# A change to a kernel

A Trainium2 kernel in raw Bass. Each change is traced through the code before it is run; then its result is given, and at the end why.

## The inputs

From the reference program:

~~~python
D_MODEL = 1024
BATCH = 1
SEQ = 1024
DEPTH = 2
CHUNK = 64
N_EVEN = (DEPTH + 1) // 2
N_ODD = DEPTH // 2
A_HEADS = 8
A_KV_HEADS = 2
A_HEAD_DIM = 64
A_WINDOW = 128
A_WIN_CHUNKS = A_WINDOW // CHUNK
ROPE_THETA = 10000.0
B_HEADS = 4
B_HEAD_DIM = 128
B_CONV = 4
NORM_EPS = 1e-6
C_WIDTH = D_MODEL
C_HEADS = 4
C_BLOCK = C_WIDTH // C_HEADS
C_CONV = 4
C_EXP = 8.0
N_GROUPS = 4
EXPERTS_PER_GROUP = 8
N_EXPERTS = N_GROUPS * EXPERTS_PER_GROUP
TOP_K_INNER = 2
D_EXPERT = 512
MOE_BLOCK = 128
DN_ALPHA = (2.0 * DEPTH) ** 0.25
DN_BETA = (8.0 * DEPTH) ** -0.25
LN_EPS = 1e-5
A_Q = A_HEADS * A_HEAD_DIM
A_KV = A_KV_HEADS * A_HEAD_DIM
B_W = B_HEADS * B_HEAD_DIM
HYB_IN = A_Q + 2 * A_KV + 4 * B_W + 2 * B_HEADS
HYB_MIX = A_Q + B_W
HYB_SPLITS = [A_Q, A_Q + A_KV, A_Q + 2 * A_KV, A_Q + 2 * A_KV + 3 * B_W,
              A_Q + 2 * A_KV + 4 * B_W, A_Q + 2 * A_KV + 4 * B_W + B_HEADS]
kernel_name = "hybrid_swa_deltanet_rglru_hmoe"
F32 = jnp.float32
~~~

The reference program's inputs, by name, type and shape:

~~~text
x: float32 [1, 1024, 1024]
positions: int32 [1, 1024]
hyb_w_in: float32 [1, 1024, 2824]
hyb_sinks: float32 [1, 8]
hyb_conv_w: float32 [1, 4, 1536]
hyb_a_log: float32 [1, 4]
hyb_dt_bias: float32 [1, 4]
hyb_norm_g: float32 [1, 128]
hyb_w_out: float32 [1, 1024, 1024]
rec_w_in: float32 [1, 1024, 2048]
rec_conv_w: float32 [1, 4, 1024]
rec_conv_b: float32 [1, 1024]
rec_w_a: float32 [1, 4, 256, 256]
rec_b_a: float32 [1, 1024]
rec_w_x: float32 [1, 4, 256, 256]
rec_b_x: float32 [1, 1024]
rec_lambda: float32 [1, 1024]
rec_w_out: float32 [1, 1024, 1024]
moe_rg_w: float32 [2, 1024, 4]
moe_rg_b: float32 [2, 4]
moe_re_w: float32 [2, 1024, 32]
moe_re_b: float32 [2, 32]
moe_w_gate: float32 [2, 32, 1024, 512]
moe_w_up: float32 [2, 32, 1024, 512]
moe_w_down: float32 [2, 32, 512, 1024]
ln_g: float32 [2, 2, 1024]
ln_b: float32 [2, 2, 1024]
~~~

## The kernel

This version passes the check below. Parts that the changes do not touch are left out, as marked.

~~~python
from contextlib import ExitStack
import numpy as np
import concourse.bass as bass
from concourse import mybir
from concourse.alu_op_type import AluOpType as ALU
ACT = mybir.ActivationFunctionType
F32 = mybir.dt.float32
F32R = mybir.dt.float32r
I32 = mybir.dt.int32
BF16 = mybir.dt.bfloat16
AX = mybir.AxisListType.X
P = 128
SEQ = 1024
# ... lines 14 to 19 left out
CONV = 4
# ... lines 21 to 24 left out
EXPERTS = GROUPS * PER_GROUP
ROUTES = GROUPS + EXPERTS
F = 512
FC = F // P
OVERFLOW = 18
TABLE = EXPERTS + OVERFLOW + 2
BLOCKS = EXPERTS + 2 * OVERFLOW + 2
STATIC, LIGHT = 4, 14
L = P // 2
NOBODY = 1 << 20
PIECE = 2048
RAW, EARLY, SPLIT = 6, 3, 4
# ... lines 37 to 42 left out
    return sum(kind in kinds for kind in KIND[:n])
C_ID, C_UTRI, C_USTRICT, C_ONES = 0, P, 2 * P, 3 * P
C_AMASK = 4 * P
C_IOTA = C_AMASK + P
C_INV = C_IOTA + P
# ... lines 48 to 54 stand in the diff
    c = np.zeros((P, N_CONST), np.float32)
    p = np.arange(P)
    i, j = p[:, None], p[None, :]
    c[:, C_ID:C_ID + P] = i == j
    c[:, C_UTRI:C_UTRI + P] = i <= j
# ... lines 60 to 65 left out
    c[:, C_INV] = np.where(p % A_HD < half, -1.0, 1.0) * inv[p % half]
    for t in range(2 * NT):
        c[:, C_TOKEN + 3 * t] = t * P
        c[:, C_TOKEN + 3 * t + 1] = p + 1
        c[:, C_TOKEN + 3 * t + 2] = t % NT * P
# ... lines 71 to 76 stand in the diff
        self.eng, self.sem, self.base, self.n = eng, sem, base, 0
    def link(self, ins):
        self.n += 1
        ins.then_inc(self.sem, 1)
        self.eng.wait_ge(self.sem, self.base + self.n)
def program(nc, a, out):
    ctx = ExitStack()
    with ctx:
        def sb(name, shape, dt=F32, scope=ctx):
            return scope.enter_context(nc.sbuf_tensor(name, shape, dt))
# ... lines 87 to 91 left out
        def sem(name):
            stage_sems.append(nc.alloc_semaphore(name))
            return stage_sems[-1]
# ... lines 95 to 100 left out
        ps = ctx.enter_context(nc.psum_tensor("ps", [P, 8, HALF], F32))
# ... lines 102 to 105 left out
        cst = sb("cst", [P, N_CONST])
# ... lines 107 to 111 left out
        m = Machine(nc, a, sb, sb_both, sem, ps, h, h_r, hT, hT_r, hT_b, cst, rows, gates, src_idx, dst_idx, ctl, h_dram, y_dram)
# ... lines 113 to 119 left out
        for layer in range(2):
# ... lines 121 to 128 left out
            with experts:
                raw = sb(f"raw{layer}", [P, EARLY, PIECE], scope=experts)
                landed = [sem(f"landed{layer}{slot}") for slot in range(RAW)]
                route = Route(m, layer, experts)
# ... lines 133 to 135 left out
class Machine:
    def __init__(self, nc, a, sb, sb_both, sem, ps, h, h_r, hT, hT_r, hT_b, cst, rows, gates, src_idx, dst_idx, ctl, h_dram, y_dram):
        self.nc, self.a, self.sb, self.sem = nc, a, sb, sem
        self.sb_both, self.h_r, self.hT_r, self.hT_b = sb_both, h_r, hT_r, hT_b
        self.ps, self.h, self.hT, self.cst, self.rows = ps, h, hT, cst, rows
        self.gates, self.src_idx, self.dst_idx, self.ctl = gates, src_idx, dst_idx, ctl
        self.h_dram, self.y_dram = h_dram, y_dram
    def c(self, at, n=P):
        return self.cst[:, at:at + n]
# ... lines 145 to 156 left out
    nc, a, sb, sem = m.nc, m.a, m.sb, m.sem
# ... lines 158 to 183 left out
def project(m, qT, kT, v_tok, z, bkq, bkq_r, vb, vb_r, beta, g_raw):
    nc, a, sb, sem, ps, hT = m.nc, m.a, m.sb, m.sem, m.ps, m.hT
    scope = ExitStack()
    with scope:
# ... lines 188 to 200 left out
        raw = sb("raw", [P, 2, CONV - 1 + SEQ], scope=scope)
# ... lines 202 to 222 left out
        with nc.Block() as block:
            @block.sync
            def _(sp):
# ... lines 226 to 235 left out
                sp.dma_start(m.cst[:], a["cst"]).then_inc(s_in, 16)
# ... lines 237 to 239 left out
                def turn_halves(n):
# ... lines 241 to 243 left out
                    for b in range(4):
                        to, of = SUB * b, SUB * (b ^ 1)
                        sp.dma_start(sq[to:to + SUB, n % 2, :], raw[of:of + SUB, n % 2, CONV - 1:]).then_inc(s_rot[n % 2], 16)
# ... lines 247 to 305 left out
            def _(act):
                steps = Steps(act, s_act)
                def take_w(n):
# ... lines 309 to 311 left out
                    act.activation(w_hi(n), w_ch[:, n % 2], ACT.Copy).then_inc(w_taken, 1)
                for t in range(NT):
                    if t % 2 == 0:
# ... lines 315 to 319 left out
                        for chunks, high in x_hi_parts:
                            act.activation(high[:, :, cols], hT[:, chunks, cols], ACT.Copy).then_inc(x_taken, 1)
# ... lines 322 to 325 left out
                    act.activation(small[:, t, :], ps[:, t % 4, P:P + 8], ACT.Copy).then_inc(evac, 1)
# ... lines 327 to 345 left out
                for n in range(N_CH):
# ... lines 347 to 351 left out
                    else:
# ... lines 353 to 356 left out
                        act.activation(raw[:, n % 2, CONV - 1:].rearrange("p (u f) -> p u f", u=2), out, ACT.Copy).then_inc(evac, 1)
# ... lines 358 to 375 left out
            def _(v):
                steps = Steps(v, s_dve)
                steps.link(v.memset(eps[:], NORM_EPS))
                v.memset(raw[:, :, 0:CONV - 1], 0.0).then_inc(zero, 1)
# ... lines 380 to 382 left out
                for q in range(4):
                    cols = slice(2 * q * P, 2 * (q + 1) * P)
                    v.wait_ge(proj, 2 * q + 2)
                    for k, (chunks, high) in enumerate(x_hi_parts):
                        v.wait_ge(x_taken, 2 * q + k + 1)
                        take_low(v, x_lo[:, chunks, cols], hT[:, chunks, cols], high[:, :, cols]).then_inc(x_split, 1)
# ... lines 389 to 428 left out
                def finish_tile(n):
                    kind, i = ORDER[n]
                    both = ps[:, 4 + 2 * (n % 2):6 + 2 * (n % 2), :]
                    if kind == "r":
                        v.wait_ge(s_rot[n % 2], 64 * (1 + sum(KIND[b] == "r" for b in range(n % 2, n, 2))))
                        dst = qT[:, i, :] if i < 4 else kT[:]
                        steps.link(v.tensor_tensor(dst, raw[:, n % 2, CONV - 1:], cos, ALU.mult))
                        steps.link(v.tensor_tensor(tmp, sq[:, n % 2, :], sin, ALU.mult))
                        v.tensor_tensor(dst, dst, tmp, ALU.add).then_inc(fin, 1)
                    else:
                        v.wait_ge(post, ahead(n, "qkv") + 1)
                        v.tensor_tensor(vb[:, :, i, :], both.rearrange("p u (t f) -> p (u t) f", f=P),
                                        beta[:, :, i:i + 1].to_broadcast([P, NT, P]), ALU.mult).then_inc(fin, 1)
# ... lines 442 to 444 left out
                def divide(n):
                    kind, i = ORDER[n]
                    kq = int(kind == "q")
                    dst = bkq[:, kq, i, :]
# ... lines 449 to 475 left out
        self.banks_read, self.queries_scaled, self.scratch = banks_read, queries_scaled, scratch
# ... lines 477 to 479 left out
def delta_keys(m, block, scope, v_tok, v_back, s_v, bkq, kbg, kg, attnT, beta, g_raw, Gc, glast, at_dram, bt_dram, s_sys, joins, inverse):
    nc, sb, sem, ps = m.nc, m.sb, m.sem, m.ps
    H, C = B_HEADS, P // 2
# ... lines 483 to 493 left out
    bank = lambda b: ps[:, b, :].rearrange("p (h w) -> p h w", w=P)
    col = lambda x: x[:, :, None].to_broadcast([P, H, P])
    span = lambda t: slice(t * P, (t + 1) * P)
    @block.tensor
    def _(pe):
        pe.matmul(ps[:, 0, 0:NT * H], m.c(C_UTRI), g_raw[:].rearrange("p t h -> p (t h)"),
                  start=True, stop=True).then_inc(summed, 1)
        pe.transpose(ps[0:NT * H, 7, 0:P], beta[:].rearrange("p t h -> p (t h)"), m.c(C_ID)).then_inc(b_turned, 1)
# ... lines 502 to 529 left out
    def _(act):
        act.wait_ge(b_turned, 1)
        act.activation(bT[:], ps[0:NT * H, 7, 0:P], ACT.Copy).then_inc(bt_out, 1)
        act.wait_ge(gc_out, 1)
        act.activation(bg[:], Gc[:], ACT.Exp).then_inc(bg_exp, 1)
        for t in range(NT):
# ... lines 536 to 547 left out
            act.activation(ends[:, j], g[:, :, P - 1], ACT.Copy).then_inc(gexp, 1)
# ... lines 549 to 566 left out
    def _(v):
# ... lines 568 to 572 left out
        def last_gap(t):
            v.wait_ge(gexp, t + 1)
            v.tensor_tensor(kgs[:, t % 2], ends[:, t % 2], Gc[:, t], ALU.subtract).then_inc(diff, 1)
        last_gap(0)
        v.wait_ge(bg_out, 1)
        for t in range(NT):
# ... lines 579 to 582 left out
            v.tensor_tensor(kg[:, t], bank(4 * j + 3), col(kgs[:, j]), ALU.mult).then_inc(keys_out, 1)
# ... lines 584 to 606 left out
def keys_and_attention(m, qT, kT, v_tok, bkq, kbg, kg, attnT, beta, g_raw, Gc, glast, at_dram, bt_dram, s_sys, joins, inverse):
    nc, sb, sem, ps, hT = m.nc, m.sb, m.sem, m.ps, m.hT
    scope = ExitStack()
    C = P // 2
    with scope:
# ... lines 612 to 617 left out
        s_dve, s_v, before = sem("att_dve"), sem("att_v_back"), sem("att_v_zero")
        sunk, shared, spread, share_out = (sem(f"att_{x}") for x in ("sunk", "shared", "spread", "share_out"))
        sink, below = m.rows[:, R_SINK:R_SINK + 8], mx[:, 0, 4, :]
        raw = lambda t: ps[:, 2 * (t % 2):2 * (t % 2) + 2, :].rearrange("p b (h w) -> p (b h) w", w=P)
        with nc.Block() as block:
# ... lines 623 to 743 left out
            def _(act):
                def exps(t):
# ... lines 746 to 749 left out
                    for hd in range(A_HEADS):
                        src = raw(t)[:, hd] if t else s[:, 0, hd]
# ... lines 752 to 756 left out
                def copy_p(t):
# ... lines 758 to 760 left out
                    act.activation(pT[:, t % 2].rearrange("p h w -> p (h w)"), ps[:, 4:6, :].rearrange("p b f -> p (b f)"),
                                   ACT.Copy).then_inc(p_out, 1)
                def copy_share(t):
# ... lines 764 to 768 left out
                    act.activation(share[:, t % 2, :], ps[:, 7, :], ACT.Copy).then_inc(share_out, 1)
# ... lines 770 to 776 left out
class Inverse:
    def __init__(self, m, scope, at_dram, bt_dram, t_dram, s_sys, s_inv):
        sb, sem = m.sb, m.sem
# ... lines 780 to 790 left out
    def load(self, sp):
        sp.wait_ge(self.written, 16 * NT * P // SUB)
        sp.dma_start(self.A[:], self.at_dram.rearrange("h t b j i -> (h t b) j i")).then_inc(self.loaded, 16)
# ... lines 794 to 831 left out
        self.both = space[:, :, 0:2].rearrange("p j n h w -> p j (n h) w")
# ... lines 833 to 846 left out
def delta_net(m, z, bkq, vb, kbg, kg, attnT, beta, glast, joins, w_out):
    nc, sb, sem, ps, hT = m.nc, m.sb, m.sem, m.ps, m.hT
    scope = ExitStack()
    H = B_HEADS
    PAIRS = NT // 2
    with scope:
# ... lines 853 to 867 left out
        bank = lambda b: ps[:, b, :].rearrange("p (h w) -> p h w", w=P)
        head = lambda b, hd: ps[:, b, hd * P:(hd + 1) * P]
        col = lambda x: x[:, :, None].to_broadcast([P, H, P])
# ... lines 871 to 883 left out
        with nc.Block() as block:
# ... lines 885 to 1052 left out
            def _(act):
                act.wait_ge(zeroed, 1)
                act.wait_ge(s_norm, 16)
                def copy_uw(t):
# ... lines 1057 to 1061 left out
                    act.activation(u[:, j], bank(TB(t)), ACT.Copy).then_inc(uw_out, 1)
# ... lines 1063 to 1072 left out
                def copy_y(t):
                    act.wait_ge(y_turned, t + 1)
                    act.activation(hT[:, 4:8, span(t)], bank(YB), ACT.Copy, scale=norm_g[:, 0:1]).then_inc(y_done, 1)
# ... lines 1076 to 1083 left out
def recurrent(m, gate, gate_r, w_first):
    nc, a, sb, sem, ps, hT = m.nc, m.a, m.sb, m.sem, m.ps, m.hT
    scope = ExitStack()
    with scope:
# ... lines 1088 to 1100 left out
        raw = gate[:, 5:KC, :].rearrange("p c s -> p (c s)")[:, 0:2 * (CONV - 1 + SEQ)].rearrange("p (j s) -> p j s", j=2)
# ... lines 1102 to 1109 left out
        N = 2 * KC
        ROWS = {1: (0,), 2: (1,), 3: (2, 3), 4: (4,), 5: (5, 6), 6: (7,)}
        with nc.Block() as block:
# ... lines 1113 to 1166 left out
            def _(act):
                def take_w(n):
                    if n >= 2:
                        act.wait_ge(s_w[n % 2], 16 * (n // 2))
                    act.activation(w_hi[:, n % 2], w_ch[:, n % 2], ACT.Copy).then_inc(w_taken, 1)
                def take_branch(hd):
# ... lines 1173 to 1180 left out
                    for kt in range(2):
                        act.activation(branch[hd][kt], xr[:, 2 * hd + kt, :], ACT.Copy).then_inc(ax_taken, 1)
# ... lines 1183 to 1185 left out
                    act.activation(ax_hi[:, hd % 2], w_ax[:, :, hd], ACT.Copy).then_inc(ax_taken, 1)
                take_w(0)
                for c in range(KC):
                    act.activation(x_hi[:, c, :], hT[:, c, :], ACT.Copy).then_inc(x_taken, 1)
# ... lines 1190 to 1193 left out
                for n in range(KC):
# ... lines 1195 to 1197 left out
                    act.activation(raw[:, n % 2, CONV - 1:].rearrange("p (u f) -> p u f", u=2),
                                   ps[:, 2 * (n % 2):2 * (n % 2) + 2, :], ACT.Copy).then_inc(evac, 1)
# ... lines 1200 to 1227 left out
            def _(v):
                steps = Steps(v, s_dve)
                v.memset(raw[:, :, 0:CONV - 1], 0.0).then_inc(zero, 1)
# ... lines 1231 to 1257 left out
                for n in range(KC):
                    v.wait_ge(evac, n + 1)
                    dst = xr[:, n, :]
# ... lines 1261 to 1313 left out
class LayerNorm:
# ... lines 1315 to 1341 left out
    def shift(self, pool, t):
# ... lines 1343 to 1346 left out
        sb = lambda x, shape: m.sb(f"{x}_rt{layer}", shape, scope=scope)
# ... lines 1348 to 1351 left out
        self.rank = sb("rank", [P, 2, NT])
        self.one = sb("one", [P, 2, NT, EXPERTS])
        self.seen = sb("seen", [P, EXPERTS])
def mix_and_route(m, layer, raw, landed, y, route, half_there):
    nc, a, sb, sem, ps, h, hT, cst = m.nc, m.a, m.sb, m.sem, m.ps, m.h, m.hT, m.cst
    scope = ExitStack()
    n_ = lambda x: f"{x}_o{layer}"
    with scope:
# ... lines 1360 to 1373 left out
        both = sb(n_("both"), [P, NT, EXPERTS], BF16, scope=scope)
# ... lines 1375 to 1389 left out
        masked, counted = sem(n_("masked")), sem(n_("counted"))
        chosen, ranked, placed, tabled, s_dve = (sem(n_(x)) for x in ("chosen", "ranked", "placed", "tabled", "dve"))
        order = [("y", 0), ("y", 1), ("w", 0), ("w", 1), ("y", 2), ("w", 2), ("w", 3), ("y", 3),
                 ("w", 4), ("w", 5), ("y", 4), ("w", 6), ("w", 7), ("y", 5), ("y", 6), ("y", 7)]
        if half_there:
            order = [("y", 0)] + [("w", n) for n in range(KC)] + [("y", t) for t in range(1, NT)]
# ... lines 1396 to 1403 left out
        BATCHES = [slice(0, 4), slice(4, 7), slice(7, 8)]
        LG, RK = slice(0, 4 * ROUTES), slice(4 * ROUTES, 4 * (ROUTES + EXPERTS))
        where = lambda k, part, n: ps[:, 6 + k % 2, part].rearrange("p (t r) -> p t r", t=4)[:, 0:n, :]
# ... lines 1407 to 1410 left out
        with nc.Block() as block:
# ... lines 1412 to 1418 left out
            def _(sp):
                for n in range(there, KC):
                    sp.dma_start(w_out[:, n, :], a["w_out"][layer][:, n, :]).then_inc(s_w[n], 16)
                residual = a["x"] if layer == 0 else m.h_dram
                for t in range(NT):
                    sp.dma_start(h[:, t, :], residual[span(t), :]).then_inc(s_h[t], 16)
                    if t == 0:
                        sp.dma_start(ln[:], a["ln"][layer, 0].partition_broadcast(P)).then_inc(s_ln, 16)
                        sp.dma_start(ln_col[:], a["ln_col"][layer]).then_inc(s_ln, 16)
                        sp.dma_start(w_route[:], a["w_route"][layer]).then_inc(s_wr, 16)
# ... lines 1429 to 1435 left out
            def _(pe):
# ... lines 1437 to 1481 left out
                def rank(k):
                    pe.wait_ge(chosen, k + 1)
                    if k:
                        pe.wait_ge(counted, k)
                    else:
                        pe.wait_ge(masked, 1)
                    first = BATCHES[k].start
                    for t in range(first, BATCHES[k].stop):
                        out = where(k, RK, 4)[:, t - first, :]
                        ones = ([seen_before[:, k - 1, :]] if k else []) + [both[:, b, :] for b in range(first, t)]
                        mm = pe.matmul(out, strict, both[:, t, :], start=True, stop=not ones)
                        for n, x in enumerate(ones):
                            mm = pe.matmul(out, all_ones, x, start=False, stop=(n == len(ones) - 1))
                    mm.then_inc(ranked, 1)
# ... lines 1496 to 1548 left out
            def _(v):
# ... lines 1550 to 1552 left out
                v.tensor_tensor(fold[:], m.c(C_ID, ROUTES), m.c(C_ID + C, ROUTES), ALU.add).then_inc(folds, 1)
                v.tensor_copy(masks[:], cst[:, C_USTRICT:C_USTRICT + 2 * P].rearrange("p (k w) -> p k w", k=2)).then_inc(masked, 1)
# ... lines 1555 to 1588 left out
                def shift(t):
# ... lines 1590 to 1599 left out
                def choose_one(t, g, e, f, sc):
# ... lines 1601 to 1615 left out
                    v.tensor_tensor(both[:, t, :], route.one[:, 0, t, :], route.one[:, 1, t, :], ALU.add).then_inc(chosen, 1)
                def choose(k):
# ... lines 1618 to 1623 left out
                    v.tensor_tensor(lg, where(k, LG, n), bias[:, None, :].to_broadcast([P, n, ROUTES]), ALU.add).then_inc(read, 1)
# ... lines 1625 to 1645 left out
                    v.tensor_tensor(both[:, at, :], route.one[:, 0, at, :], route.one[:, 1, at, :], ALU.add).then_inc(chosen, 1)
                def count(k):
                    at, seen = BATCHES[k], route.seen[:]
# ... lines 1649 to 1652 left out
                    elif k:
                        v.tensor_tensor(seen_before[:, 1, :], seen, seen_before[:, 0, :], ALU.add).then_inc(counted, 1)
                    else:
                        v.tensor_copy(seen_before[:, 0, :], seen).then_inc(counted, 1)
# ... lines 1657 to 1701 left out
            def _(act):
                for kind, n in order:
                    if kind == "y":
                        act.activation(y_hi[:, :, span(n)], y_in[:, :, span(n)], ACT.Copy).then_inc(y_taken, 1)
                    else:
                        if n >= there:
                            act.wait_ge(s_w[n], 16)
                        act.activation(w_hi[:, n, :], w_out[:, n, :], ACT.Copy).then_inc(w_taken, 1)
                for t in range(NT):
# ... lines 1711 to 1722 left out
                                             scale=ln_col[:, 0, c:c + 1], bias=ln_col[:, 1, c:c + 1])
                        if t == LAST:
                            ins.then_inc(low_out, 1)
                    if t < LAST:
                        ins.then_inc(low_out, 1)
# ... lines 1728 to 1738 stand in the diff
    def __init__(self, m, layer, route, scope, scratch):
        sb = lambda x, shape: m.sb(f"{x}_ov{layer}", shape, scope=scope)
        sem = lambda x: m.sem(f"{x}_ov{layer}")
        self.m, self.route = m, route
        spare = m.hT[:, 5, :]
        cut = lambda at, n: spare[:, at:at + n]
        self.NB = NB = TABLE - EXPERTS
        self.cand = cut(0, 2 * NT * EXPERTS).rearrange("p (x e) -> p x e", e=EXPERTS)
# ... lines 1747 to 1767 stand in the diff
            for k in range(2):
                mm = pe.matmul(self.m.ps[:, 5, 0:self.NB], self.slot[:, x, :], self.blk[:, x, k, :],
                               start=(x == k == 0), stop=(x == 2 * NT - 1 and k == 1))
        if part:
            mm.then_inc(self.tabled, 1)
    def exps(self, act):
# ... lines 1774 to 1802 stand in the diff
        for of_expert, n in ((self.ov[:, 2:3, :], 0), (self.load[:, 2:3, :], 5)):
            link(v.tensor_tensor(self.cand, one, of_expert.to_broadcast([P, NK, EXPERTS]), ALU.mult))
            link(v.tensor_reduce(self.k[:, n, :], self.cand, AX, ALU.add))
    def places(self, v):
        link = self.steps.link
        first, hi, bl, used, rank, ranks = (self.k[:, n, :] for n in range(6))
# ... lines 1809 to 1818 left out
    def assign(self, v):
        m, link = self.m, self.steps.link
        NK, NB = 2 * NT, self.NB
        bl, rank = self.k[:, 2, :], self.k[:, 4, :]
        iota = lambda n: m.cst[:, None, C_IOTA:C_IOTA + n].to_broadcast([P, NK, n])
        wide = lambda x, n: x[:, :, None].to_broadcast([P, NK, n])
        v.tensor_tensor(self.slot, iota(P), wide(rank, P), ALU.is_equal)
        at_block = self.cand[:, :, 0:NB]
        link(v.tensor_tensor(at_block, iota(NB), wide(bl, NB), ALU.is_equal))
        for k in range(2):
            token = m.cst[:, C_TOKEN + k:C_TOKEN + 3 * NK:3, None].to_broadcast([P, NK, NB])
# ... lines 1830 to 1854 stand in the diff
        v.wait_ge(self.tabled, 1)
        val, none, row = m.ps[:, 5, 0:NB], self.tab[:, 0, :], self.tab[:, 1, :]
        link(v.tensor_scalar(none, val, 0.0, float(NOBODY), ALU.is_equal, ALU.mult))
        link(v.scalar_tensor_tensor(row, val, -1.0, none, ALU.add, ALU.add))
        link(v.tensor_scalar(none, val, float(SEQ), -float(SEQ), ALU.is_gt, ALU.mult))
# ... lines 1860 to 1864 left out
        link, gates, vd = self.steps.link, self.m.gates, self.vd
# ... lines 1866 to 1871 left out
def expert_blocks(m, layer, raw, landed, route, out, w_next):
    nc, a, sb, sem, ps, cst, hT = m.nc, m.a, m.sb, m.sem, m.ps, m.cst, m.hT
    scope = ExitStack()
    n_ = lambda x: f"{x}_e{layer}"
    with scope:
# ... lines 1877 to 1890 left out
        gu = sb(n_("gate_up"), [P, 2, F], scope=scope)
        fold = sb(n_("fold64"), [P, L], scope=scope)
        over = Overflow(m, layer, route, scope, gu[:].rearrange("p k f -> p (k f)"))
# ... lines 1894 to 1896 left out
        act_g, hid = hT[:, 4, 0:F], hT[:, 4, F:2 * F]
        ring = ([raw[:, slot, :] for slot in range(EARLY)] + [more[:, slot, :] for slot in range(RAW - EARLY - 1)]
                + [hT[:, 6:8, :].rearrange("p a b -> p (a b)")])
        taken, split, used = sem(n_("taken")), sem(n_("split")), sem(n_("used"))
        x_turned, x_high, x_split, silu, hid_out, h_turned, h_high, h_split, y_out, y_free = (sem(n_(q)) for q in
            ("x_turned", "x_high", "x_split", "silu", "hid_out", "h_turned", "h_high", "h_split", "y_out", "y_free"))
        idx_src, idx_dst, go = sem(n_("idx_src")), sem(n_("idx_dst")), sem(n_("dma_may_go"))
        gate_out, up_out, y_high, folds = (sem(n_(q)) for q in ("gate_out", "up_out", "y_high", "folds"))
        gathered = [sem(n_(f"gathered{j}")) for j in range(2)]
        scattered = [sem(n_(f"scattered{j}")) for j in range(2)]
        def every_block(eng, body, between=None):
# ... lines 1908 to 1911 left out
            eng.wait_ge(over.listed, 1)
            eng.wait_ge(over.ready, 1)
# ... lines 1914 to 1921 left out
        start = lambda q: isinstance(q, int) and q == 0
        first = lambda q, j: start(q) and j == 0
        light = lambda q, j: j == 1 and not (isinstance(q, int) and 2 * q < STATIC)
        light_before = lambda q, j: j == 0 and not (isinstance(q, int) and 2 * q <= STATIC)
# ... lines 1926 to 1933 stand in the diff
                at = k if first(q, j) else 6 * j - 2 + k
                self.q, self.at = q, at
                self.raw, self.split = at % RAW, at % SPLIT
                self.early = start(q)
            def number(self, back=0):
                return 12 * self.q + self.at - back
            def before(self, back):
                return not self.early or self.at >= back
            def landings(self):
                return 16 * (12 // RAW * self.q + self.at // RAW + 1)
        with nc.Block() as block:
            @block.sync
            def _(sp):
                def expert(b):
# ... lines 1948 to 1966 stand in the diff
                    if not first(q, j):
                        e = expert(b - 1)
                        for k in range(4, 6):
                            load(e, k, Piece(q, j, k))
                sp.wait_ge(gathered[0], 16)
# ... lines 1972 to 1978 stand in the diff
                last_token, last_row = pool.to_reg(SEQ - 1), pool.to_reg(2 * SEQ - 1)
                def column(b):
                    if isinstance(b, int) and b < STATIC:
                        return b
                    return pool.value_load(m.ctl[0:1, bass.ds(BLOCKS + b, 1)], min_val=0, max_val=TABLE - 1)
# ... lines 1984 to 2004 left out
                def body(q, j):
                    b = 2 * q + j
                    if isinstance(q, int) and b + 2 == STATIC:
                        pool.wait_ge(over.listed, 1)
# ... lines 2009 to 2023 left out
            def _(pe):
# ... lines 2025 to 2039 left out
                def out_of_hidden(p, c0, both):
                    pe.wait_ge(split, p.number() + 1)
                    for c in range(c0, c0 + 2):
                        for half in range(2):
# ... lines 2044 to 2046 left out
                            if both:
                                mm = two(pe, ps[:, 6 + half, :], hid_hi[:, c, :], w, c == 0, c == FC - 1)
                            else:
                                mm = three(pe, ps[:, 6 + half, :], (hid_hi[:, c, :], hid_lo[:, c, :]), w, c == 0, c == FC - 1)
                    mm.then_inc(used, 1)
# ... lines 2052 to 2058 stand in the diff
                    for k in range(2):
                        for c in range(FC):
                            mm = pe.matmul(ps[:, 4, k * F // 2 + c * L:k * F // 2 + (c + 1) * L], gu[:, k, c * P:(c + 1) * P], fold[:],
                                           start=True, stop=True)
                    mm.then_inc(h_turned, 1)
                def body(q, j):
# ... lines 2065 to 2068 left out
                    if light_before(q, j):
                        pe.wait_ge(gate_out, q - 2)
# ... lines 2071 to 2087 left out
                    if not first(q, j):
# ... lines 2089 to 2091 left out
                        for k in range(2):
                            out_of_hidden(Piece(q, j, 4 + k), 2 * k, False)
                def between(b):
                    if b == 0:
# ... lines 2096 to 2103 stand in the diff
                pe.wait_ge(h_split, 2 * r + 2)
                pe.wait_ge(y_out, 2 * r + 1)
                for k in range(2):
                    out_of_hidden(Piece(r, 2, k), 2 * k, True)
                pe.wait_ge(x_split, 2 * r + 3)
                mix_and_turn(pe)
            @block.scalar
            def _(act):
                def take(p):
                    act.wait_ge(landed[p.raw], p.landings())
                    if p.before(SPLIT):
                        act.wait_ge(used, p.number(SPLIT - 1))
                    act.activation(w_hi[:, p.split, :], ring[p.raw], ACT.Copy).then_inc(taken, 1)
                def take_x(b, j, both):
                    act.wait_ge(x_turned, b + 1)
                    if both:
                        act.activation(x_hi[:, j, :, hi_cols], by_chunk(0, 2)[:, :, hi_cols], ACT.Copy).then_inc(x_high, 1)
                    else:
                        act.activation(x_hi[:, j].rearrange("p c w -> p (c w)"), ps[:, 0:2, :].rearrange("p b f -> p (b f)"),
                                       ACT.Copy).then_inc(x_high, 1)
                def take_hidden(b):
                    act.wait_ge(h_turned, b + 1)
                    act.activation(hid_hi[:].rearrange("p c w -> p (c w)"), ps[:, 4, :], ACT.Copy).then_inc(h_high, 1)
                def take_folded(b):
                    act.wait_ge(hid_out, b + 1)
                    act.activation(hid_hi[:, :, hi_cols], halved(hid[:, 0:F // 2]), ACT.Copy).then_inc(h_high, 1)
                def copy_y(b, j, done, both):
                    act.wait_ge(used, done)
                    act.wait_ge(y_free, b + 1)
                    out = ps[:, 6:8, :].rearrange("p b f -> p (b f)")
                    if both:
                        act.activation(y[0:L, j, :], out[0:L], ACT.Copy).then_inc(y_high, 1)
                    else:
# ... lines 2137 to 2147 stand in the diff
                def activate_folded(b):
                    act.wait_ge(h_turned, b + 1)
                    act.activation(act_g[:, 0:F // 2], ps[:, 4, 0:F // 2], ACT.Silu).then_inc(silu, 1)
                def body(q, j):
                    b = 2 * q + j
# ... lines 2153 to 2163 left out
                    else:
# ... lines 2165 to 2174 left out
                        else:
                            take(Piece(q, j, 4))
                            act.wait_ge(hid_out, b)
# ... lines 2178 to 2198 left out
            def _(v):
                def rest(p):
                    v.wait_ge(taken, p.number() + 1)
                    v.tensor_tensor(w_lo[:, p.split, :], ring[p.raw], w_hi[:, p.split, :].bitcast(F32), ALU.subtract
                                    ).then_inc(split, 1)
                def rest_x(b, j, both):
                    v.wait_ge(x_high, b + 1)
                    if both:
                        v.tensor_tensor(x_hi[:, j, :, lo_cols], by_chunk(0, 2)[:, :, hi_cols], x_hi[:, j, :, hi_cols].bitcast(F32),
                                        ALU.subtract).then_inc(x_split, 1)
                    else:
                        v.tensor_tensor(x_lo[:, j].rearrange("p c w -> p (c w)"), ps[:, 0:2, :].rearrange("p b f -> p (b f)"),
                                        x_hi[:, j].bitcast(F32).rearrange("p c w -> p (c w)"), ALU.subtract).then_inc(x_split, 1)
                def multiply(b, done, after_light):
                    v.wait_ge(silu, b + 1)
# ... lines 2214 to 2220 stand in the diff
                def rest_hidden(b):
                    v.wait_ge(h_high, b + 1)
                    v.tensor_tensor(hid_lo[:].rearrange("p c w -> p (c w)"), ps[:, 4, :],
                                    hid_hi[:].bitcast(F32).rearrange("p c w -> p (c w)"), ALU.subtract).then_inc(h_split, 1)
                def rest_folded(b):
# ... lines 2226 to 2232 left out
                def body(q, j):
                    b = 2 * q + j
                    if light_before(q, j):
                        for k in range(3):
                            rest(Piece(q, j, k))
                        multiply_folded(b - 1)
                        rest(Piece(q, j, 3))
                        rest_folded(b - 1)
                        rest(Piece(q, j, 4))
                        rest(Piece(q, j, 5))
# ... lines 2243 to 2251 stand in the diff
                        rest(Piece(q, j, 5))
                    else:
                        if not first(q, j):
                            rest(Piece(q, j, 0))
                            multiply(b - 1, 4 if start(q) else 12 * q + 6 * j - 4, False)
# ... lines 2257 to 2267 left out
                def between(b):
                    if b == 0:
                        over.listing(v)
                    if b == 1:
                        over.finish(v)
# ... lines 2273 to 2280 stand in the diff
                r = every_block(v, body, between)
                rest(Piece(r, 2, 0))
                rest(Piece(r, 2, 1))
                multiply_folded(2 * r + 1)
# ... lines 2285 to 2287 left out
def combine(m, layer, out, w_next, scope, y, ln, diag, rows_there):
    nc, a, sb, sem, ps, h, hT = m.nc, m.a, m.sb, m.sem, m.ps, m.h, m.hT
# ... lines 2290 to 2310 left out
    def transfer(sp):
        sp.wait_ge(rows_there, 1)
        rows = m.y_dram.rearrange("(k t p) d -> t k p d", k=2, p=P)
        for t in range(NT):
            for k in range(2):
                sp.dma_start(y[:, t, k, :], rows[t, k]).then_inc(s_y[t][k], 16)
            if t == 1 and last:
                sp.dma_start(ln[:, 0, :], a["ln"][layer, 1, 0].partition_broadcast(P)).then_inc(s_ln, 16)
            if t == 2 and last:
                sp.dma_start(ln[:, 1, :], a["ln"][layer, 1, 1].partition_broadcast(P)).then_inc(s_shift, 16)
# ... lines 2321 to 2364 left out
        steps = Steps(v, s_dve)
        link = steps.link
# ... lines 2367 to 2487 left out
~~~

## The check

Each version is built for the chip and then run in the instruction-level simulator with its race detector on. The run must end, and the outputs must be finite and agree with the reference within bounds. A version can fail by a data race, a semaphore race, a deadlock, NaN or inf, wrong values, a read of memory that it has not written, or a refusal by the build. The simulator fills memory that was never written with NaN and refuses most reads of bytes that still belong to an earlier tile.

## Change 1, to the kernel above

~~~diff
--- before.py
+++ after.py
@@ -48,7 +48,8 @@
 C_TOKEN = C_INV + 1
 C_COLUMN = C_TOKEN + 3 * 2 * NT
 C_DOWN = C_COLUMN + BLOCKS - EXPERTS
-N_CONST = C_DOWN + EXPERTS
+C_KEY = C_DOWN + EXPERTS
+N_CONST = C_KEY + 2
 R_SINK, R_ALOG, R_DT, R_ROUTE = 0, 8, 12, 16
 N_ROW = R_ROUTE + 2 * ROUTES
 def constants():
@@ -71,6 +72,8 @@
     c[:, C_COLUMN:C_DOWN:2] = EXPERTS + np.arange((BLOCKS - EXPERTS) // 2)
     c[:, C_COLUMN + 1:C_DOWN:2] = EXPERTS + OVERFLOW
     c[:, C_DOWN:C_DOWN + EXPERTS] = 100 - np.arange(EXPERTS)
+    c[:, C_KEY] = np.where(p < STATIC, NOBODY, p + 1)
+    c[:, C_KEY + 1] = np.where((p >= STATIC) & (p < EXPERTS), p, 0)
     return c
 class Steps:
     def __init__(self, eng, sem, base=0):
@@ -1728,11 +1731,14 @@
                     if t < LAST:
                         act.wait_ge(routed, t + 1)
                         act.activation(by_route[:, t % 2, :], halves, ACT.Copy).then_inc(routed_out, 1)
-def load_piece(sp, m, layer, e, k, dst, landed):
+def load_piece(sp, m, layer, e, k, dst, landed, chunks_apart=False):
     name = ("moe_w_gate", "moe_w_up", "moe_w_down")[k // 2]
     w = m.a[name][layer, bass.ds(e, 1)]
     chunks = KC if k < 4 else FC
-    src, steps = w.rearrange("e (p c) f -> p (e c) f", c=chunks), chunks // 2
+    if chunks_apart:
+        src, steps = w.rearrange("e (c p) f -> p (e c) f", c=chunks), chunks // 2
+    else:
+        src, steps = w.rearrange("e (p c) f -> p (e c) f", c=chunks), chunks // 2
     at = (k % 2) * steps
     sp.dma_start(dst.rearrange("p (c f) -> p c f", c=steps), src[:, at:at + steps, :]).then_inc(landed, 16)
 class Overflow:
@@ -1747,21 +1753,34 @@
         self.blk = m.hT_b[:, 5, 2 * 512:2 * 512 + 2 * 2 * NT * NB].rearrange("p (x k e) -> p x k e", k=2, e=NB)
         self.ov = cut(836, 4 * EXPERTS).rearrange("p (k e) -> p k e", e=EXPERTS)
         self.tab = cut(964, 3 * NB).rearrange("p (k e) -> p k e", e=NB)
-        self.pairs = scratch[:, 0:(EXPERTS - STATIC) ** 2].rearrange("p (i j) -> p i j", j=EXPERTS - STATIC)
-        self.cnt = scratch[0:1, 0:NB * EXPERTS].rearrange("p (n e) -> p n e", e=EXPERTS)
         self.slot = m.hT_b[:, 2, :].rearrange("p (b w) -> p b w", w=P)
         self.k = sb("k", [P, 6, 2 * NT])
         self.load = sb("load", [P, 3, EXPERTS])
-        self.order = sb("order", [1, EXPERTS - STATIC])
         self.g4 = sb("g4", [P, NT, GROUPS])
         self.vd = sb("vd", [P, 2, NT])
         self.ids = sb("ids", [1, 2 * BLOCKS + 1])
         self.counted, self.assigned, self.tabled, self.ready = sem("counted"), sem("assigned"), sem("tabled"), sem("ready")
         self.listed = sem("listed")
+        self.compared, self.ordered, self.offset, self.passed = sem("compared"), sem("ordered"), sem("offset"), sem("passed")
+        self.less = sb("less", [EXPERTS, EXPERTS])
+        self.perm = sb("perm", [EXPERTS, EXPERTS - STATIC])
+        self.col = sb("col", [EXPERTS, 3])
         self.s_exp, self.exp_out, self.s_dve = sem("exp_in"), sem("exp_out"), sem("dve")
     def count(self, pe):
         pe.matmul(self.m.ps[:, 5, 0:EXPERTS], self.m.c(C_ONES), self.route.seen[:], start=True, stop=True
+                  )
+        pe.matmul(self.m.ps[0:EXPERTS, 5, 2 * EXPERTS:2 * EXPERTS + 1], self.route.seen[:], self.m.c(C_ONES, 1), start=True, stop=True
                   ).then_inc(self.counted, 1)
+    def rank(self, pe):
+        pe.wait_ge(self.compared, 1)
+        ps, c, N = self.m.ps, self.m.cst, EXPERTS - STATIC
+        pe.matmul(ps[:, 5, EXPERTS:2 * EXPERTS], c[0:EXPERTS, C_ONES:C_ONES + P], self.less[:], start=True, stop=True)
+        pe.matmul(ps[0:1, 5, 3 * EXPERTS:3 * EXPERTS + N], c[0:EXPERTS, C_KEY + 1:C_KEY + 2], self.perm[:], start=True, stop=True
+                  ).then_inc(self.ordered, 1)
+    def owners(self, pe):
+        pe.wait_ge(self.offset, 1)
+        pe.matmul(self.m.ps[0:1, 5, 4 * EXPERTS:4 * EXPERTS + OVERFLOW + 1], self.col[:, 2:3],
+                  self.m.cst[0:EXPERTS, C_ID:C_ID + OVERFLOW + 1], start=True, stop=True).then_inc(self.passed, 1)
     def table(self, pe, part):
         pe.wait_ge(self.assigned, 1)
         for x in range(part * NT, (part + 1) * NT):
@@ -1774,29 +1793,38 @@
         act.wait_ge(self.s_exp, 2)
         act.activation(self.g4[:], self.g4[:], ACT.Exp)
         act.activation(self.vd[:, 0, :], self.vd[:, 0, :], ACT.Exp).then_inc(self.exp_out, 1)
-    def offsets(self, v):
+    def compare(self, v):
         self.steps = steps = Steps(v, self.s_dve)
         m, rt, ov, link = self.m, self.route, self.ov, steps.link
         v.tensor_tensor(self.g4[:], rt.lg[:, :, 0:GROUPS], rt.gmax[:, :, None].to_broadcast([P, NT, GROUPS]), ALU.subtract
                         ).then_inc(self.s_exp, 1)
         v.tensor_tensor(self.vd[:, 0, :], rt.top[:, 1, :], rt.top[:, 0, :], ALU.subtract).then_inc(self.s_exp, 1)
+        v.memset(ov[:, 3, :], 1.0)
+        v.memset(self.load[:, 2, :], 0.0)
+        v.wait_ge(self.counted, 1)
+        key, N = self.load[:, 0, :], EXPERTS - STATIC
+        v.scalar_tensor_tensor(key, m.ps[:, 5, 0:EXPERTS], float(EXPERTS), m.c(C_IOTA, EXPERTS), ALU.mult, ALU.add)
+        link(v.scalar_tensor_tensor(self.col[:, 0:1], m.ps[0:EXPERTS, 5, 2 * EXPERTS:2 * EXPERTS + 1], float(EXPERTS),
+                                    m.cst[0:EXPERTS, C_KEY:C_KEY + 1], ALU.mult, ALU.add))
+        link(v.tensor_scalar(self.less[:], key[0:EXPERTS], self.col[:, 0:1], None, ALU.is_ge))
+        link(v.tensor_reduce(self.col[:, 1:2], self.less[:, STATIC:], AX, ALU.add))
+        v.tensor_scalar(self.perm[:], m.cst[0:EXPERTS, C_IOTA:C_IOTA + N], self.col[:, 1:2], float(N - 1), ALU.add, ALU.is_equal
+                        ).then_inc(self.compared, 1)
+    def offsets(self, v):
+        m, ov, link = self.m, self.ov, self.steps.link
         magic, down = float(1.5 * 2 ** 23), 127.0 / 256.0
-        v.memset(ov[:, 3, :], 1.0)
-        v.wait_ge(self.counted, 1)
-        key, rank, shift = (self.load[:, n, :] for n in range(3))
-        movable, N = slice(STATIC, EXPERTS), EXPERTS - STATIC
-        v.memset(shift, 0.0)
-        link(v.scalar_tensor_tensor(key, m.ps[:, 5, 0:EXPERTS], float(EXPERTS), m.c(C_IOTA, EXPERTS), ALU.mult, ALU.add))
-        link(v.tensor_tensor(self.pairs, key[:, None, movable].to_broadcast([P, N, N]), key[:, movable, None].to_broadcast([P, N, N]),
-                             ALU.is_lt))
-        link(v.tensor_reduce(rank[:, 0:N], self.pairs, AX, ALU.add))
-        link(v.tensor_scalar(shift[:, movable], rank[:, 0:N], float(LIGHT), float(L), ALU.is_lt, ALU.mult))
+        shift = self.load[:, 2, :]
+        v.wait_ge(self.ordered, 1)
+        link(v.tensor_scalar(shift[:, STATIC:], m.ps[:, 5, EXPERTS + STATIC:2 * EXPERTS], float(LIGHT), float(L), ALU.is_lt, ALU.mult))
         link(v.tensor_tensor(ov[:, 0, :], m.ps[:, 5, 0:EXPERTS], shift, ALU.add))
         link(v.tensor_scalar(ov[:, 0, :], ov[:, 0, :], 1.0 / P, -1.0 / P - down, ALU.mult, ALU.add))
         link(v.tensor_scalar(ov[:, 0, :], ov[:, 0, :], magic, None, ALU.add))
         link(v.tensor_scalar(ov[:, 0, :], ov[:, 0, :], magic, 0.0, ALU.subtract, ALU.max))
         link(v.tensor_tensor_scan(ov[:, 1, :], ov[:, 3, :], ov[:, 0, :], 0.0, ALU.mult, ALU.add))
-        link(v.tensor_tensor(ov[:, 2, :], ov[:, 1, :], ov[:, 0, :], ALU.subtract))
+        v.tensor_tensor(ov[:, 2, :], ov[:, 1, :], ov[:, 0, :], ALU.subtract)
+        link(v.tensor_scalar(self.less[:], ov[0:EXPERTS, 1, :], m.cst[0:EXPERTS, C_TOKEN + 1:C_TOKEN + 2], None, ALU.is_lt))
+        v.tensor_reduce(self.col[:, 2:3], self.less[:], AX, ALU.add).then_inc(self.offset, 1)
+        v.wait_ge(self.offset, 1)
     def firsts(self, v):
         NK, link = 2 * NT, self.steps.link
         one = self.route.one[:].rearrange("p x t e -> p (x t) e")
@@ -1830,25 +1858,20 @@
             ins = v.tensor_tensor(self.blk[:, :, k, :], at_block, token, ALU.mult)
         ins.then_inc(self.assigned, 1)
     def listing(self, v):
-        m, link, NB, ids, cnt = self.m, self.steps.link, self.NB, self.ids, self.cnt
-        cst, inc, order = m.cst, self.ov[0:1, 1, :], self.order
-        N = EXPERTS - STATIC
-        rank, pairs = self.load[0:1, 1, 0:N], self.pairs[0:1]
-        col = slice(BLOCKS, 2 * BLOCKS)
-        link(v.memset(ids[:], 0.0))
-        link(v.tensor_tensor(pairs, rank[:, None, :].to_broadcast([1, N, N]),
-                             cst[0:1, C_IOTA:C_IOTA + N, None].to_broadcast([1, N, N]), ALU.is_equal))
-        link(v.tensor_tensor(pairs, pairs, cst[0:1, None, C_IOTA + STATIC:C_IOTA + EXPERTS].to_broadcast([1, N, N]), ALU.mult))
-        link(v.tensor_reduce(order[:], pairs, AX, ALU.add))
+        m, link, ids = self.m, self.steps.link, self.ids
+        cst, inc, N = m.cst, self.ov[0:1, 1, :], EXPERTS - STATIC
+        order = m.ps[0:1, 5, 3 * EXPERTS:3 * EXPERTS + N]
+        v.wait_ge(self.ordered, 1)
+        v.wait_ge(self.passed, 1)
+        v.memset(ids[:, EXPERTS:BLOCKS], 0.0)
+        link(v.tensor_copy(ids[:, 0:STATIC], cst[0:1, C_IOTA:C_IOTA + STATIC]))
         v.tensor_copy(ids[:, STATIC:EXPERTS:2], order[:, LIGHT:])
-        link(v.tensor_copy(ids[:, STATIC + 1:EXPERTS:2], order[:, 0:LIGHT]))
-        v.tensor_copy(ids[:, BLOCKS:BLOCKS + EXPERTS], ids[:, 0:EXPERTS])
+        v.tensor_copy(ids[:, STATIC + 1:EXPERTS:2], order[:, 0:LIGHT])
         v.tensor_copy(ids[:, BLOCKS + EXPERTS:2 * BLOCKS], cst[0:1, C_COLUMN:C_DOWN])
-        link(v.tensor_tensor(cnt, inc[:, None, :].to_broadcast([1, NB, EXPERTS]),
-                             cst[0:1, C_IOTA:C_IOTA + NB, None].to_broadcast([1, NB, EXPERTS]), ALU.is_le))
-        link(v.tensor_reduce(ids[:, EXPERTS:EXPERTS + 2 * (OVERFLOW + 1):2], cnt[:, 0:OVERFLOW + 1, :], AX, ALU.add))
-        link(v.tensor_scalar(ids[:, EXPERTS:BLOCKS], ids[:, EXPERTS:BLOCKS], float(EXPERTS - 1), None, ALU.min))
-        link(v.tensor_scalar(ids[:, 2 * BLOCKS:], inc[:, EXPERTS - 1:EXPERTS], float(EXPERTS // 2 - 3), None, ALU.add))
+        v.tensor_scalar(ids[:, 2 * BLOCKS:], inc[:, EXPERTS - 1:EXPERTS], float(EXPERTS // 2 - 3), None, ALU.add)
+        link(v.tensor_scalar(ids[:, EXPERTS:EXPERTS + 2 * (OVERFLOW + 1):2], m.ps[0:1, 5, 4 * EXPERTS:4 * EXPERTS + OVERFLOW + 1],
+                             float(EXPERTS - 1), None, ALU.min))
+        link(v.tensor_copy(ids[:, BLOCKS:BLOCKS + EXPERTS], ids[:, 0:EXPERTS]))
         v.tensor_copy(m.ctl[:], ids[:]).then_inc(self.listed, 1)
     def finish(self, v):
         m, link, NB = self.m, self.steps.link, self.NB
@@ -1926,8 +1949,6 @@
         light_two_before = lambda q, j: j == 1 and not (isinstance(q, int) and 2 * q <= STATIC)
         hi_cols, lo_cols = slice(0, L), slice(L, P)
         by_chunk = lambda bank, n: ps[:, bank:bank + n, :].rearrange("p b (c w) -> p (b c) w", w=P)
-        natural = lambda x: x.rearrange("p (w c) -> p w c", c=FC)
-        by_chunk_last = lambda x: x.rearrange("p (c w) -> p w c", c=FC)
         halved = lambda x: x.rearrange("p (c w) -> p c w", w=L)
         class Piece:
             def __init__(self, q, j, k):
@@ -1948,19 +1969,19 @@
                     if isinstance(b, int) and b < STATIC:
                         return b
                     return sp.value_load(m.ctl[0:1, bass.ds(b, 1)], min_val=0, max_val=EXPERTS - 1)
-                def load(e, k, p):
+                def load(e, k, p, of_light=False):
                     if p.early and p.at < EARLY:
                         return
                     if p.before(RAW):
                         sp.wait_ge(split, p.number(RAW - 1))
-                    load_piece(sp, m, layer, e, k, ring[p.raw], landed[p.raw])
+                    load_piece(sp, m, layer, e, k, ring[p.raw], landed[p.raw], of_light and k >= 4)
                 def body(q, j):
                     b = 2 * q + j
                     e = expert(b)
                     if light_before(q, j):
                         e_before = expert(b - 1)
                         for at, k in enumerate((0, 1, 4, 5, 2, 3)):
-                            load(e_before if k >= 4 else e, k, Piece(q, j, at))
+                            load(e_before if k >= 4 else e, k, Piece(q, j, at), True)
                         return
                     for k in range(4):
                         load(e, k, Piece(q, j, k))
@@ -1972,7 +1993,7 @@
                 r = every_block(sp, body)
                 e = expert(2 * r + 1)
                 for k in range(4, 6):
-                    load(e, k, Piece(r, 2, k - 4))
+                    load(e, k, Piece(r, 2, k - 4), True)
                 transfer(sp)
             @block.gpsimd
             def _(pool):
@@ -2052,7 +2073,7 @@
                 def turn_hidden(b):
                     pe.wait_ge(hid_out, b + 1)
                     for c in range(FC):
-                        mm = pe.transpose(ps[:, 4, c * P:(c + 1) * P], hid[:, c * P:(c + 1) * P], m.c(C_ID))
+                        mm = pe.transpose(ps[:, 4, c * P:(c + 1) * P], hid[:, c::FC], m.c(C_ID))
                     mm.then_inc(h_turned, 1)
                 def fold_and_turn(done):
                     pe.wait_ge(up_out, done)
@@ -2096,8 +2117,10 @@
                         over.table(pe, 0)
                         over.table(pe, 1)
                 over.count(pe)
+                over.rank(pe)
                 idle(m, pe, 7, 3)
                 turn_x(0, 1)
+                over.owners(pe)
                 pe.wait_ge(folds, 1)
                 r = every_block(pe, body, between)
                 fold_and_turn(r - 1)
@@ -2137,11 +2160,11 @@
                         act.activation(y[:, j, :], out, ACT.Copy).then_inc(y_out, 1)
                 def copy_gate(done):
                     act.wait_ge(used, done)
-                    act.activation(by_chunk_last(gu[:, 0, :]), natural(ps[:, 2, :]), ACT.Copy).then_inc(gate_out, 1)
+                    act.activation(gu[:, 0, :], ps[:, 2, :], ACT.Copy).then_inc(gate_out, 1)
                 def copy_up(done, n):
                     act.wait_ge(used, done)
                     act.wait_ge(gate_out, n)
-                    act.activation(by_chunk_last(gu[:, 1, :]), natural(ps[:, 3, :]), ACT.Copy).then_inc(up_out, 1)
+                    act.activation(gu[:, 1, :], ps[:, 3, :], ACT.Copy).then_inc(up_out, 1)
                 def activate(b, done):
                     act.wait_ge(used, done)
                     act.activation(act_g, ps[:, 2, :], ACT.Silu).then_inc(silu, 1)
@@ -2214,7 +2237,7 @@
                     v.wait_ge(used, done)
                     if after_light:
                         v.wait_ge(h_split, b)
-                    v.tensor_tensor(by_chunk_last(hid), natural(act_g), natural(ps[:, 3, :]), ALU.mult).then_inc(hid_out, 1)
+                    v.tensor_tensor(hid, act_g, ps[:, 3, :], ALU.mult).then_inc(hid_out, 1)
                 def multiply_folded(b):
                     v.wait_ge(silu, b + 1)
                     v.tensor_tensor(hid[:, 0:F // 2], act_g[:, 0:F // 2], ps[:, 4, F // 2:], ALU.mult).then_inc(hid_out, 1)
@@ -2243,9 +2266,9 @@
                     elif light_two_before(q, j):
                         for k in range(2):
                             rest(Piece(q, j, k))
+                        multiply(b - 1, 12 * q + 4, True)
                         add_y(j, q - 2)
                         rest(Piece(q, j, 2))
-                        multiply(b - 1, 12 * q + 4, True)
                         rest(Piece(q, j, 3))
                         rest(Piece(q, j, 4))
                         rest_hidden(b - 1)
@@ -2273,8 +2296,9 @@
                     if b == 2:
                         over.gate(v)
                 v.tensor_tensor(fold[:], m.c(C_ID, L), m.c(C_ID + L, L), ALU.add).then_inc(folds, 1)
+                over.compare(v)
+                rest(Piece(0, 0, 0))
                 over.offsets(v)
-                rest(Piece(0, 0, 0))
                 over.firsts(v)
                 rest(Piece(0, 0, 1))
                 rest_x(0, 0, False)
~~~

### Trace

1. The hunks, in order.
- Constants: two new `cst` columns, `C_KEY` (NOBODY for p<4, else p+1) and `C_KEY+1` (p for 4≤p<32).
- `load_piece`: optional `(c p)` row layout.
- `Overflow.__init__`: `pairs`, `cnt`, `order` go; tiles `less` [32,32], `perm` [32,28], `col` [32,3] and semaphores `compared`, `ordered`, `offset`, `passed` come.
- PE: `count` gains a column matmul; new `rank`, `owners`; all write bank 5.
- DVE: `offsets` splits into `compare` and `offsets`; `listing` reads PSUM results.
- `natural`, `by_chunk_last` removed; light down-weights load `(c p)`; `turn_hidden` reads `hid[:, c::FC]`; `copy_gate`, `copy_up`, `multiply` become plain.
- `multiply` moves ahead of `add_y`; call order on PE and DVE changes.

2. Bank 5 columns (EXPERTS=32, N=28, NB=52−32=20): counts 0:32, ranks 32:64, count column 64 (partitions 0–31), order 96:124, owners 128:147, table 0:20. Every new matmul has `start=True, stop=True` and PE issues it before `table` opens its group in this bank, so clearing the bits harms no group; the data stay. Only the table overlaps the counts.

3. Bank ordering, `count` to `rank`. `counted` sits on the second matmul. The Trainium skill, "TensorE: Matmul & The Clock Gate", states that matmuls end in program order, so it covers both. DVE reads bank 5 twice after `v.wait_ge(self.counted, 1)`; the link follows the second read, and three later instructions precede `compared`. `rank` begins with `pe.wait_ge(self.compared, 1)`, which keeps its writes behind those reads.

4. The `key` write carries no link of its own; the next instruction (`col[:, 0:1]`) is linked before `less` reads `key`. The passing code had this shape (`v.memset(shift, 0.0)` unlinked, then a link), but the real argument is the Trainium skill, "VectorE: DVE Perf Modes": a semaphore removes the stale read, and here one stands between. The memsets of `ov[:, 3]` and `load[:, 2]` are likewise followed by several links.

5. Does `rank` run with a row-tile hazard? Both matmuls have K=32 from partition 0, so the same row tile; outputs start at partition 0. Legal, fp32 operands in SBUF.

6. Rank values. `key[j] = 32·count_j + j`; `col0[p] = 32·count_p + p + 1`. `less[p, j] = key_j ≥ key_p + 1`, that is key_p < key_j. For p<4, NOBODY=1048576 exceeds the largest key (32·1024+31), so those rows are 0. The ones-matmul gives column j = number of movable p below j, the old rank. `col1[p]` = number of movable keys above p = 27 − rank_p. `perm[p, r] = (r + col1 == 27)`, so r = rank_p. Rows p<4 have col1=0 and hit r=27, but their weight in `C_KEY+1` is 0. `order[r]` is the expert of rank r, as before.

7. `offsets`. After `v.wait_ge(self.ordered, 1)` DVE reads bank 5 in two linked instructions, then rewrites `less`; PE's read of `less` finished before `ordered`. `ov[:, 2]` is unlinked, followed by the linked `less` write; `firsts` reads it after `v.wait_ge(self.offset, 1)`. `owners` waits on `offset`, so its bank-5 write follows DVE's reads.

8. Owner values. `C_TOKEN+1` holds p+1 (t=0). `less[p, e] = inc_e < p+1`, equal to inc_e ≤ p for integers; the reduce gives the old `cnt` sum for n=p. The identity matmul moves p=0..18 to partition 0, 19 columns. BLOCKS = 32+36+2 = 70; `ids[32:70:2]` has 19 entries. `memset ids[32:70]` precedes a link, then the strided min. `ids[0:4]` now holds 0..3 rather than 0, copied to `ids[70:74]`; static blocks bypass `ctl`. All 141 entries are written: 0:4, 4:32, 32:70, 70:102, 102:140, 140.

9. Deadlock at the start? PE: count, rank (needs `compared`, which needs only `counted`), `turn_x(0, 1)`, owners (needs `offset`). DVE: compare, `rest(Piece(0,0,0))` needing ACT's `taken` 1 on an early piece, offsets needing `ordered`. `rest_x(0,...)` comes after `offsets`, so nothing PE waits on is behind `owners`. ACT's opening order is left out.

10. `listing` against `table`. `listing` now reads `ps[0:1, 5, 96:124]` and `ps[0:1, 5, 128:147]`; before the change it read SBUF only. `table` writes `ps[:, 5, 0:20]`, same bank and quadrant 0. What orders them? `table` waits only `pe.wait_ge(self.assigned, 1)`; `assigned` is incremented at the end of `assign`. `listing` waits on `ordered` and `passed`, both raised before `table`. DVE's `between` runs `listing` at b==0 and `finish` at b==1. PE's `between` shows `if b == 0:` and, two lines on, `over.table(pe, 0)`, `over.table(pe, 1)`; the line between (2096–2097 region) is partly left out.

11. Where is `assign` called? Its call is not printed. The DVE `between` shows only listing, finish, gate, so `places` and `assign` fall in the prologue after `firsts` (lines left out before `every_block`), hence before `listing`. So `assigned` is raised before `listing` starts, and it cannot order `table` after the reads. In the other direction, the first DVE wait on `tabled` is in `finish`, after `listing`. `listed` is waited on at the end of the static part of `every_block` and by pool, not visibly before `table`.

12. Could block semaphores order them by accident? The diff's hunk starts at old line 2096 with `over.table(pe, 0)`, directly after line 2095 `if b == 0:`. This corrects step 10: nothing is hidden between them, so PE runs both table parts at b==0, the same point at which DVE lists. Body 0 on PE waits on `split` counts that DVE raises in body 0, before `listing`; DVE body 0 waits on `taken` and `x_high`, raised before `table`. Neither side then waits on the other: 32 accumulating matmuls into bank 5 run unordered with three DVE reads of bank 5. The Trainium skill, "PSUM — Partial Sum Buffer", states that disjoint columns of one bank and quadrant still collide between a TensorE write and a VectorE read.

13. Hidden layout. Heavy blocks: `hid` natural, chunk c = columns c, c+4, …, so partition p holds f = 4p+c, matching `(p c)` rows. Light blocks: `gu` natural, chunk c = 128c..128c+127, matching `(c p)`, selected by `of_light and k >= 4` in the `light_before` branch and the tail. Consistent.

14. Moved `multiply`: it needs `silu`, `used ≥ 12q+4`, `h_split ≥ b - 1` (the body's `b`). Piece numbers at j=1 are 12q+4+k, so `used` needs only earlier pieces already split. `add_y` is left out.

15. Weighing. Values, shapes and start-up waits hold. The one fault is the unordered pair in steps 10–12: `table`'s writes and `listing`'s new reads of bank 5, quadrant 0, present on every schedule as a missing edge. The forecast is a data race by PSUM bank conflict; the uncertainty lies in the left-out body of `every_block`.

Verdict before the run: it fails with a data race (chance of passing: 30 in 100).

### Result

The version failed with a data race.

~~~text
PsumBankConflict: PSUM bank conflict (core 0): DVE READ(ps) and the earlier PE WRITE(ps) both use PSUM bank 5, partitions 0-31, and nothing orders them: the earlier instruction is PE instruction #2698 and engine DVE is only synchronized with PE instructions through #2668.
Prior Instruction I-6158 :  PE Matmult out=[dt.float32@ps_set+2560:[[4096, 128], [1, 20]]] in=[dt.bfloat16@hT_b_set+11364:[[16384, 128], [1, 20]], dt.bfloat16@hT_b_set+4352:[[16384, 128], [1, 128]]] start_tensor_calc=False stop_tensor_calc=False tile_size=(128, 128) tile_position=(0, 0) 
Current Instruction I-7588 : DVE TensorCopy wait:S[dve_ov0]>=23 out=[dt.float32@ids_ov0_set+4:[[141, 1], [2, 14]]] in=[dt.float32@ps_set+2670:[[4096, 1], [1, 14]]] 
~~~

## Trying a fix

Steps 10 to 12 found this fault. Column 2670−2560=110 is `order[:, LIGHT:]` in `listing`; PE #2698 is a `table` matmul into bank 5, and DVE is synchronized only through #2668. `table` must wait for `listed`, raised after all bank-5 reads in `listing`; one wait covers both order copies and the owners read.

~~~diff
--- before.py
+++ after.py
@@ -1784,4 +1784,5 @@
     def table(self, pe, part):
         pe.wait_ge(self.assigned, 1)
+        pe.wait_ge(self.listed, 1)
         for x in range(part * NT, (part + 1) * NT):
             for k in range(2):
~~~

`listed` follows the linked owners read and both order copies, so the table writes come after every bank-5 read of `listing`; `finish` already waits for `tabled`. The new risk is a deadlock: `listing` needs only `ordered` and `passed`, both raised by PE before the blocks, but DVE's left-out body 0 must need nothing from PE beyond body 0. That is likely. A second fault in the reordered `multiply` or the light layout may still be hidden. Chance of passing: 83 in 100.

The patched version passed the check.

The run confirms the added edge and shows no deadlock from it; the patched version was not run on a chip. The patch cures the fault. It gives up the overlap of `table` with `listing`, including the two `tensor_copy` instructions after the last PSUM read. The forecast guessed at the left-out DVE body 0, and the run bears it out. The moved `multiply` and the `(c p)` layout were not tested alone.

## Why change 1 failed

The page named in step 12 gives the rule: two engines must not use one bank and quadrant at once, even at different addresses.

Before the change `listing` read only SBUF, so it could run beside `table`, and `finish` waited on `tabled` before it read the bank.

By that page, a chip on which the two overlap in time raises `PSUM_COLLISION` and can read wrong expert ids (not run).

The trace in hindsight. Step 12 decided it: it placed both `table` parts and `listing` at `b == 0` with no wait between them, and the message names such a pair.

Step 10 says falsely that the line between `if b == 0:` and `over.table(pe, 0)` "is partly left out". No line stands there, as step 12 corrected.

Step 11 says falsely that `places` and `assign` stand in lines left out between `firsts` and `every_block`. The diff's hunk ends at old line 2280, with `rest_x(0, 0, False)`, and `r = every_block(v, body, between)` is line 2281, so nothing is left out there. The calls stand in lines that are not printed. The step's conclusion holds all the same: the earlier write in the message is a `table` matmul, which had waited on `assigned`, so `assigned` was raised before that read of `listing`.

Step 12 inferred the waits of body 0 from left-out lines, and step 14 lacked `add_y`. The message settles that `every_block` gave no accidental order. The patched version's pass shows that the ranks, the layouts and the moved `multiply` together satisfy the check.

To carry over. When a change moves a VectorE read from SBUF to a PSUM result, list every access of TensorE or ScalarE to that bank and quadrant, earlier or later and whatever its columns, and find the waits that order each one against the new read.
